# A change to a kernel

A Trainium2 kernel in Tile. Each change is traced through the code before it is run; then its result is given, and at the end why.

## The inputs

From the reference program:

~~~python
D_MODEL = 1024
BATCH = 1
SEQ = 256
DEPTH = 2
DN_HEADS = 4
DN_DK = 128
DN_DV = 128
DN_CONV = 4
DN_CHUNK = 64
DN_WIDTH = DN_HEADS * DN_DV
POOL_WINDOWS = (2, 4, 8, 16)
POOL_GROUP = 128
POOL_WIDTH = POOL_GROUP * len(POOL_WINDOWS)
SA_HEADS = 4
SA_HEAD_DIM = 128
SA_WIDTH = SA_HEADS * SA_HEAD_DIM
IDX_HEADS = 4
IDX_DIM = 64
TOPK_MAX = 256
Q_BLOCK = 128
ROPE_THETA = 10000.0
NORM_EPS = 1e-6
N_BRANCH = 3
BRANCH_WIDTH = 512
SPLIT_SIZES = (DN_WIDTH, DN_WIDTH, DN_WIDTH, DN_WIDTH, DN_HEADS, DN_HEADS,
               POOL_WIDTH, POOL_WIDTH,
               SA_WIDTH, SA_WIDTH, SA_WIDTH, SA_WIDTH, IDX_HEADS * IDX_DIM, IDX_DIM, IDX_HEADS,
               N_BRANCH * D_MODEL)
IN_WIDTH = sum(SPLIT_SIZES)
HEAD_DIM = 64
H_SB = 4
H_FOX = 4
H_MLA = 4
H_DIL = 4
N_HEADS_OUT = H_SB + H_FOX + H_MLA + H_DIL
D_MIX = N_HEADS_OUT * HEAD_DIM
MLA_Q_LORA = 256
MLA_KV_LORA = 128
MLA_NOPE = 64
MLA_ROPE = 32
MLA_V = HEAD_DIM
N_BR = len(DIL_BRANCHES)
N_GROUPS = 4
def setup_inputs(seed=0):
    out = dict(first_inputs(seed))
    for name, value in second_inputs(seed + 1).items():
        if name != "x":
            out[name + "_2"] = value
    return out
def setup_inputs(seed=0):
    import zlib
    import numpy as np
    out = dict(_drawn_inputs(seed))
    spreads = {}
    factors = {'gate_b': 7.077,
     'dn_onorm': 4.514,
     'q_norm': 8.0,
     'k_norm': 8.0,
     'b_forget_2': 8.0,
     'g_cq_2': 8.0,
     'g_ckv_2': 8.0,
     'g_head_2': 5.798,
     'b_group_2': 8.0,
     'b_expert_2': 6.697}
    for name, (base, spread) in spreads.items():
        noise = np.random.default_rng([zlib.crc32(name.encode()), seed]).standard_normal(out[name].shape)
        drawn = base * np.exp(spread * noise) if base else spread * noise
        out[name] = jnp.asarray(drawn.astype(out[name].dtype))
    for name, factor in factors.items():
        out[name] = (out[name] * factor).astype(out[name].dtype)
    return out
~~~

## The kernel

This version passes the check below. Parts that the changes do not touch are left out, as marked.

~~~python
import math
from contextlib import ExitStack, contextmanager
import numpy as np
import concourse.bass as bass
import concourse.tile as tile
from concourse import mybir
F32 = mybir.dt.float32
F32R = mybir.dt.float32r
BF16 = mybir.dt.bfloat16
I32 = mybir.dt.int32
AF = mybir.ActivationFunctionType
OP = mybir.AluOpType
AX = mybir.AxisListType
PSUM = bass.MemoryType.PSUM
T = 256
D = 1024
DEPTH = 2
NEG = -1.0e30
MARK = -3.0e38
SLOTS = 64
NE = 16
ALPHA = (2.0 * DEPTH) ** 0.25
THETA = 10000.0
TOPK = 64
MAGIC = 1597463007.0
RING = 5
OUT_ORDER = (0, 1, 4, 5, 2, 3, 6, 7)
ONE = dict(w4=14, w4s=2, w2=4, w2n=16, w2s=1, w1=14, w1s=3, hi=3, lo=3, pd=4, p=2, pn=2)
TWO = dict(w4=11, w4b=5, w2=4, w2a=5, w2b=5, w1=2, w1a=6, w1b=4, w1o=16, hi=3, lo=3, pd=2, p=1, pa=2, pb=3)
MOE = dict(w4=11, w2=6, w1=6, w=19, p=8)
def _rope(half):
    j = np.arange(half, dtype=np.float32)
    inv = (np.float32(THETA) ** (-(j / np.float32(half)))).astype(np.float32)
    ang = np.arange(T, dtype=np.float32)[:, None] * inv[None, :]
    c, s = np.cos(ang), np.sin(ang)
    lay = lambda a: a.reshape(2, 128, 2 * half).transpose(1, 0, 2).reshape(128, 4 * half)
    return lay(np.concatenate([c, c], 1)), lay(np.concatenate([-s, s], 1))
def _consts():
# ... lines 39 to 59 left out
    for s in (1, 2, 4, 8, 16, 32, 64):
        b["mt%d" % s] = ((i[:, None] // (2 * s) == i[None, :] // (2 * s)) & (i[:, None] // s % 2 == 0)
                         & (i[None, :] // s % 2 == 1)) * 1.0
    b["identb"] = np.eye(128)
    b["causal"] = np.where(i[None, :] <= i[:, None], 0.0, NEG)
    b["causal01"] = (i[None, :] <= i[:, None]) * 1.0
    b["sb_t"] = np.where(i[:, None] < i[None, :], 0.0, NEG)
# ... lines 67 to 76 left out
        cnt = np.minimum(t + 1, w).astype(np.float32)
# ... lines 78 to 81 left out
    for src, off, lst, dt in ((f, fo, fl, np.float32), (b, bo, bl, ml_dtypes.bfloat16)):
# ... lines 83 to 91 left out
_FO, _FC, _BO, _BC, _BANDA, _BANDB = _consts()
_PV = {}
_W1 = {}
_W2 = {}
def _lay_t(w):
    k, n = w.shape
    return list(w.reshape(k // 128, 128, n // 128, 128).transpose(2, 1, 0, 3).reshape(n // 128, 128, k))
def _lay_n(w, kk):
    k, n = w.shape
    c = w.reshape(k // 128, 128, n).transpose(1, 0, 2)
    return [c[:, i:i + kk].reshape(128, -1) for i in range(0, k // 128, kk)]
def _pieces(groups, index):
    out = []
    for name, ps in groups:
        index[name] = (len(out), [p.shape[1] for p in ps])
        for p in ps:
            if p.shape[1] < 1024:
                p = np.concatenate([p, np.zeros((128, 1024 - p.shape[1]), p.dtype)], 1)
            out.append(p)
    return np.stack(out)
def _first_pieces(start, n):
    widths = {i0 + j: w for i0, ws in _W1.values() for j, w in enumerate(ws)}
    return [(i, widths[i]) for i in range(start, start + n)]
def arrays(inputs):
    cols = []
    def add(name, a):
        a = np.asarray(a).reshape(-1, 128)
        _PV[name] = (sum(c.shape[0] for c in cols), a.shape[0])
        cols.append(a)
# ... lines 121 to 125 left out
    pv = np.ascontiguousarray(np.concatenate(cols, 0).T)
# ... lines 127 to 130 left out
    rv = np.ascontiguousarray(np.concatenate(rows))[None, :]
    wr = np.concatenate([inputs["w_group_2"], inputs["w_expert_2"]], axis=2)
    wr = np.ascontiguousarray(wr.reshape(DEPTH, 8, 128, 20).transpose(0, 2, 1, 3))
# ... lines 134 to 166 left out
class K:
    def __init__(self, tc, ctx, I, out, stop=None):
        self.tc, self.nc, self.I, self.out, self.stop = tc, tc.nc, I, out, stop
        nc = tc.nc
        pool = lambda name, bufs, **k: ctx.enter_context(tc.tile_pool(name=name, bufs=bufs, **k))
        self.cp = pool("const", 1)
        self.xp = pool("xp", 1)
        self.sm = pool("small", 2)
        self.ring = pool("ring", RING)
        ld = nc.sync.dma_start
        const = lambda name, n, dt=F32: self.cp.tile([128, n], dt, name=name)
        self.x = self.xp.tile([128, 2, D], F32, name="x")
        xin = I["x"][0].rearrange("(b p) d -> p b d", p=128)
        nf, nb, npv, nr = _FC.shape[1], _BC.shape[1], I["pv"].shape[1], I["rv"].shape[1]
        fc, bc, pv, rv = const("fc", nf), const("bc", nb, BF16), const("pv", npv), const("rv", nr)
        self.wr = self.cp.tile([128, DEPTH, 8, 20], F32, name="wr")
        self.early, self.loads, self.bufs = [], 0, ONE
        early = lambda n: self.early.extend(
            self.load(I["p1"][0, i, :, :w], w) for i, w in _first_pieces(len(self.early), n))
        for tb in range(2):
# ... lines 187 to 192 left out
        ld(rv, bass.AP(tensor=I["rv"].tensor, offset=I["rv"].offset, ap=[[0, 128], [1, nr]]))
# ... lines 194 to 198 left out
        self.pv = {k: pv[:, o:o + n] for k, (o, n) in _PV.items()}
        self.rv = []
# ... lines 201 to 206 left out
    def phase(self, name, bufs):
        with self.tc.tile_pool(name=name, bufs=1, reuse_waits="tile") as self.wp, \
                self.tc.tile_pool(name=name + "p", bufs=1, space=PSUM, reuse_waits="tile") as self.pp:
            self.bufs, self.sub, self.loads = bufs, "", 0
            yield
    def _t(self, tag, n, name, shape, dt):
        tag = tag + self.sub if tag + self.sub in self.bufs else tag
        t = self.wp.tile([128, n], dt, name=name, tag=tag, bufs=self.bufs[tag])
        if len(shape) < 2:
            return t
        t = t[:, :math.prod(shape)]
        letters = "abcd"[:len(shape)]
        return t.rearrange("p (%s) -> p %s" % (" ".join(letters), " ".join(letters)),
                           **dict(zip(letters[:-1], shape[:-1])))
    def w4(self, name, *shape, dt=F32):
        return self._t("w4", 1024, name, shape, dt)
    def w2(self, name, *shape, dt=F32):
        return self._t("w2", 512, name, shape, dt)
    def w1(self, name, *shape, dt=F32):
        return self._t("w1", 256, name, shape, dt)
    def big(self, name, n, dt=F32):
        ts = [self.w4(name, 4, T, dt=dt) for _ in range((n + 3) // 4)]
        return [ts[i // 4][:, i % 4] for i in range(n)]
    def s(self, name, *shape, bufs=2, dt=F32):
        return self.sm.tile([128] + list(shape), dt, name=name, bufs=bufs)
    def junk(self, n):
        return self.sm.tile([128, 256], BF16, name="junk", tag="junk" + self.sub, bufs=2)[:, :n]
    def bank(self, tag=None):
        if tag is None:
            tag = "p" + self.sub if "p" + self.sub in self.bufs else "p"
        return self.pp.tile([128, 512], F32, name=tag, tag=tag, bufs=self.bufs[tag])
    def dbank(self):
        return self.bank("pd")
    def bank4(self):
        return self.bank().rearrange("p (h n) -> p h n", h=4)
    def mm(self, out, lhsT, rhs, start, stop):
        self.nc.tensor.matmul(out, lhsT, rhs, start=start, stop=stop, skip_group_check=True)
    def mm3(self, out, lhsT, rhs, start, stop):
        self.mm(out, lhsT[0], rhs[0], start, False)
        self.mm(out, lhsT[0], rhs[1], False, False)
        self.mm(out, lhsT[1], rhs[0], False, stop)
    def tr(self, out, in_):
        n = in_.shape[0]
        self.nc.tensor.transpose(out, in_, self.c["ident"][:n, :n])
    def load(self, src, n=1024):
        more = self.bufs.get("w", 0)
        if self.loads % (RING + more) < RING:
            t = self.ring.tile([128, 1024], F32, name="w", tag="w")
        else:
            t = self.wp.tile([128, 1024], F32, name="w", tag="w", bufs=more)
        self.loads += 1
        self.nc.sync.dma_start(t[:, :n], src)
        return t[:, :n]
    def split(self, a, hi, lo):
        self.nc.scalar.copy(hi, a)
        self.nc.vector.tensor_tensor(lo, a, hi.bitcast(F32), op=OP.subtract)
    def piece(self, src, n):
        w = self.early.pop(0) if self.early else self.load(src, n)
        hi = self.wp.tile([128, 1024], F32R, name="hi", tag="hi", bufs=self.bufs["hi"])[:, :n]
        lo = self.wp.tile([128, 1024], F32R, name="lo", tag="lo", bufs=self.bufs["hi"])[:, :n]
        self.split(w, hi, lo)
        return hi, lo
    def group(self, blk, l, name):
        i0, ns = (_W1 if blk == 1 else _W2)[name]
        for j, n in enumerate(ns):
            yield self.piece(self.I["p%d" % blk][l, i0 + j, :, :n], n)
    def proj_t(self, blk, l, name, act, use, per=1):
        kk = len(act[0])
        i, ps = 0, None
        for hi, lo in self.group(blk, l, name):
            v = [a.rearrange("p (k n) -> p k n", k=kk) for a in (hi, lo)]
            for j in range(per):
# ... lines 279 to 287 left out
                i += 1
    def proj_n(self, blk, l, name, act, n, use, extra=None):
        kk = len(act[0])
        k, g, ps = 0, 0, None
# ... lines 292 to 309 left out
    def rsqrt(self, dst, a):
        V = self.nc.vector
        sh = list(a.shape)
        t = self.sm.tile(sh, F32, name="rsq_t", tag="rsq_t" + self.sub)
        h = self.sm.tile(sh, F32, name="rsq_h", tag="rsq_h" + self.sub)
        V.tensor_scalar(dst.bitcast(I32), a.bitcast(I32), -0.5, MAGIC, op0=OP.mult, op1=OP.add)
        V.tensor_scalar(h, a, -0.5, None, op0=OP.mult)
        for _ in range(3):
            V.tensor_tensor(t, dst, dst, op=OP.mult)
            V.tensor_tensor(t, t, h, op=OP.mult)
            V.scalar_tensor_tensor(dst, t, 1.5, dst, op0=OP.add, op1=OP.mult)
    def rstd(self, dst, a, scale, eps):
        self.nc.vector.tensor_scalar(a, a, scale, eps, op0=OP.mult, op1=OP.add)
        self.rsqrt(dst, a)
    def softplus(self, dst, src, shape):
        nc = self.nc
        t = self.s("sp", *shape)
        nc.scalar.activation(t, src, AF.Abs)
        nc.scalar.activation(t, t, AF.Exp, scale=-1.0)
        nc.scalar.activation(t, t, AF.Ln, bias=1.0)
        nc.vector.scalar_tensor_tensor(dst, src, 0.0, t, op0=OP.max, op1=OP.add)
    def affine(self, i, dst, ps, scale, bias):
        nc = self.nc
        if i % 2:
# ... lines 334 to 345 left out
    def transposed(self, src, name, scale=None, bias=None, keep=True, table=None):
        full = self.big(name, 8) if keep else None
        hi, lo = self.big(name + "h", 8, F32R), self.big(name + "l", 8, F32R)
        for c in range(8):
            ps = self.bank()[:, :T]
            for tb in range(2):
                self.tr(ps[:, tb * 128:(tb + 1) * 128], src[tb][:, c * 128:(c + 1) * 128])
            col = lambda a: None if a is None else a[:, c:c + 1]
            f = full[c] if keep else self.w1("trf")
            r = self.affine(c, f, ps, col(scale), col(bias))
            if c == 0 and table:
                p = self.nc.scalar.preload_act_table_set(table)
                self.tc.add_manual_dep(p.ins, r.ins.name, mybir.DependencyInfo(
                    mybir.DependencyClass.NoSync, mybir.DependencyReason.DATA), reason="table")
            self.split(f, hi[c], lo[c])
        return full, (hi, lo)
    def rope(self, dst, src, cos, sin, half):
        V = self.nc.vector
        n = src.shape[1]
        bc = lambda a: a[:, None, :].to_broadcast([128, n, a.shape[1]])
        t = self.w2("ropet")[:, :n * 2 * half].rearrange("p (n d) -> p n d", n=n)
        V.tensor_tensor(t[:, :, :half], src[:, :, half:], bc(sin[:, :half]), op=OP.mult)
        V.tensor_tensor(t[:, :, half:], src[:, :, :half], bc(sin[:, half:]), op=OP.mult)
        V.tensor_tensor(dst, src, bc(cos), op=OP.mult)
        return t
    def softmax(self, ps, scale, dst):
        V = self.nc.vector
# ... lines 373 to 393 left out
    def layer1(self, l):
        nc, I, c, b = self.nc, self.I, self.c, self.b
        V, A = nc.vector, nc.scalar
        x = self.x
        pv = {k[:-1]: v for k, v in self.pv.items() if k.endswith(str(l)) and not k[:-1].endswith("_2")}
        rv = self.rv[l]
        bank, bank4, w1, w2, w4, s = self.bank, self.bank4, self.w1, self.w2, self.w4, self.s
        tok = lambda i: slice(i * 128, (i + 1) * 128)
# ... lines 402 to 414 left out
        for tb in range(2):
            A.activation(h[tb], x[:, tb], AF.Square, accum_out=ss[:, tb:tb + 1])
        self.rstd(r, ss, 1.0 / D, 1e-6)
        for tb in range(2):
            V.tensor_scalar(h[tb], x[:, tb], r[:, tb:tb + 1], None, op0=OP.mult)
        _, hT = self.transposed(h, "hT", pv["norm_g"], keep=False)
# ... lines 421 to 441 left out
        def conv(g, i, ps):
            y = z[g][:, i]
            tap = lambda j: cw[:, j * 12 + g * 4 + i:j * 12 + g * 4 + i + 1]
            A.activation(y, ps, AF.Copy, scale=tap(3))
            for j in (2, 1, 0):
                d = 3 - j
                V.scalar_tensor_tensor(y[:, d:], ps[:, :T - d], tap(j), y[:, d:], op0=OP.mult, op1=OP.add)
        def silu2(dst, src, t):
            A.activation(t, src, AF.Tanh, scale=0.5)
            V.scalar_tensor_tensor(dst, t, 1.0, src, op0=OP.add, op1=OP.mult)
# ... lines 452 to 456 left out
        zT = lambda g, h, ch: z[g][:, h, tok(ch)]
        beta, ga, gg, ea, ng = s("beta", 2, 4), s("ga", 2, 4), s("gg", 2, 4), s("ea", 4), s("ng", 2, 4)
        A.activation(beta, ba[:, :, 0:4], AF.Tanh, scale=0.5)
        V.tensor_scalar(beta, beta, 0.5, 0.5, op0=OP.mult, op1=OP.add)
# ... lines 461 to 464 left out
        V.tensor_tensor(ng, gg, bc4(ea), op=OP.mult)
        V.tensor_scalar(gg, ng, -1.0, None, op0=OP.mult)
        self.sub = "n"
        ps = bank()
# ... lines 469 to 477 left out
        self.sub = "n"
        kt = [t4("kt0"), t4("kt1")]
        sq, sk, rq, rk = s("sq", 2, 4), s("sk", 2, 4), s("rq", 2, 4), s("rk", 2, 4)
        for g, dst in ((1, sk), (0, sq)):
# ... lines 482 to 494 left out
        V.tensor_tensor(br, beta, rk, op=OP.mult)
        V.tensor_tensor(tl, tl, rk[:, 0], op=OP.mult)
        V.scalar_tensor_tensor(nkb, eg[:, 1], -1.0, br[:, 1], op0=OP.mult, op1=OP.mult)
        V.tensor_scalar(sv, beta, 0.5, None, op0=OP.mult)
        V.tensor_scalar(rq, rq, 128.0 ** -0.5, None, op0=OP.mult)
        m4 = lambda m: (c if m in c else b)[m][:, None, :].to_broadcast([128, 4, 128])
        LT, AT, TT, TN = [], [], [], []
        for ch in range(2):
# ... lines 503 to 515 left out
            L = t4("L")
# ... lines 517 to 528 left out
            V.tensor_tensor(tn, tn, m4("ident"), op=OP.add)
            V.scalar_tensor_tensor(tt, lt, -1.0, m4("mt1"), op0=OP.mult, op1=OP.mult)
            V.tensor_tensor(tt, tt, m4("ident"), op=OP.add)
# ... lines 532 to 535 left out
        for st in (2, 4, 8, 16, 32, 64):
# ... lines 537 to 563 left out
        ps = bank4()
# ... lines 565 to 567 left out
        ps = bank4()
# ... lines 569 to 571 left out
        ps = bank4()
# ... lines 573 to 575 left out
        ps = bank4()
# ... lines 577 to 580 left out
        ps = bank4()
# ... lines 582 to 585 left out
        on = [t4("on0"), t4("on1")]
# ... lines 587 to 597 left out
        V.tensor_tensor(rq2, rq, rq, op=OP.mult)
        V.tensor_tensor(so, so, rq2, op=OP.mult)
        self.rstd(ro, so, 1.0 / 128, 1e-6)
        V.tensor_tensor(ro, ro, rq, op=OP.mult)
        V.tensor_scalar(ro, ro, 0.5, None, op0=OP.mult)
        for ch in range(2):
            V.tensor_tensor(on[ch], on[ch], ro[:, ch, :, None].to_broadcast([128, 4, 128]), op=OP.mult)
        self.sub = ""
# ... lines 606 to 630 left out
        for qb in range(2):
            S = 128 * (qb + 1)
# ... lines 633 to 675 left out
        def gates(n):
            gt[n] = self.big("gt", 8)
            pt("g%d" % n, lambda j, ps: A.activation(gt[n][j], ps, AF.Tanh, scale=0.5,
                                                     bias=hgb[:, n * 8 + j:n * 8 + j + 1]))
        def branch(n, br, last):
            act = ([br[0][:, j] for j in range(4)], [br[1][:, j] for j in range(4)])
            def use(i, ps):
                if n == 1:
                    V.scalar_tensor_tensor(mg[i], gt[n][i], 1.0, ps, op0=OP.add, op1=OP.mult)
                    return
                t = w1("mt")
                V.scalar_tensor_tensor(t, gt[n][i], 1.0, ps, op0=OP.add, op1=OP.mult)
                V.tensor_tensor(mg[i], mg[i], t, op=OP.add)
                if last:
                    self.split(mg[i], mgs[0][i], mgs[1][i])
            self.proj_t(1, l, "b%d" % n, act, use, per=2)
# ... lines 692 to 697 left out
        for qb in range(2):
# ... lines 699 to 703 left out
            mk = self.sm.tile([128, T], BF16, name=f"mk{qb}")
# ... lines 705 to 708 left out
        self.sub = "s"
        oc = (w4("och", 4, T, dt=F32R), w4("ocl", 4, T, dt=F32R))
        for h in range(4):
            pT = w2("pT")
            pst = bank()
            for qb in range(2):
                S = 128 * (qb + 1)
# ... lines 716 to 730 left out
        self.sub = ""
# ... lines 732 to 744 left out
        branch(0, oa, True)
        def use(hf, tb, ps):
            cs = slice(hf * 512, (hf + 1) * 512)
            V.scalar_tensor_tensor(x[:, tb, cs], ps, 0.5, x[:, tb, cs], op0=OP.mult, op1=OP.add)
        self.proj_n(1, l, "out", mgs, 512, use)
    def layer2(self, l, xT, xs):
        nc, I, c, b = self.nc, self.I, self.c, self.b
        V, A = nc.vector, nc.scalar
        pv = {k[:-3]: v for k, v in self.pv.items() if k.endswith("_2" + str(l))}
        rv = self.rv[l]
        bank, bank4, w1, w2, w4, s = self.bank, self.bank4, self.w1, self.w2, self.w4, self.s
        half = lambda h: slice((h % 2) * 64, (h % 2) * 64 + 64)
        tok = lambda i: slice(i * 128, (i + 1) * 128)
# ... lines 758 to 777 left out
        def heads(scale, logits, nbr=1):
            pts = []
            for j in range(2):
                pt_ = (w4("pt2")[:, :768], w2("pt1")[:, :384]) if nbr == 3 else (w2("pt")[:, :384],)
                at = lambda br: pt_[br // 2][:, (br % 2) * 384:(br % 2) * 384 + 384]
                for qb in range(2):
                    S = 128 * (qb + 1)
# ... lines 785 to 803 left out
        def weigh(g, pts, values):
            parts = []
            for j in range(2):
                lst = []
                for br, p in enumerate(pts[j]):
                    lst.append((values(j, 0, br), p[:, 0:256], 0))
                    lst.append((values(j, 1, br), p[:, 256:384], 128))
                parts.append(lst)
            pv_pair(g, parts)
        def attend(g, scale, logits, values):
            weigh(g, heads(scale, logits), values)
        sbqk = w4("sbqk", 4, T)
        pt("sbqk", lambda i, ps: A.activation(sbqk[:, i], ps, AF.Copy, scale=0.125) if i < 2
           else V.tensor_copy(sbqk[:, i], ps))
        self.sub = "a"
# ... lines 819 to 832 left out
                    V.tensor_tensor(a[:, o:o + 128], a[:, o:o + 128], c["striu"], op=OP.mult)
# ... lines 834 to 840 left out
        self.sub = ""
        vv = w4("vv", 2, 512)
        pn("vv", 512, lambda g, tb, ps: A.copy(vv[:, tb], ps))
        self.sub = "a"
# ... lines 845 to 847 left out
        self.sub = ""
# ... lines 849 to 869 left out
        self.sub = "b"
        wuq = self.load(I["w_uq_2"][l].rearrange("(k p) n -> p k n", p=128), 768).rearrange("p (k n) -> p k n", k=2)
        wkv = self.load(I["w_ukv_2"][l], 512)
        mq, mk, mv = w4("mq", 4, T), w4("mk", 4, T), w2("mv", 2, 256)
        for tb in range(2):
# ... lines 875 to 896 left out
        for hp in range(2):
            def logits(j, qb, ps, br):
                h = 2 * hp + j
                self.mm(ps, mq[0:96, h, tok(qb)], mk[0:96, h, :128 * (qb + 1)], True, False)
                self.mm(ps[:, tok(qb)], b["identb"], b["causal"], False, True)
            attend(4 + hp, 96.0 ** -0.5, logits, lambda j, i, br: mv[:, i, (2 * hp + j) * 64:(2 * hp + j) * 64 + 64])
        self.sub = ""
# ... lines 904 to 925 left out
        self.sub = "b"
        for hp in range(2):
            def logits(j, qb, ps, br):
                m = br * 2 + hp
                self.mm(ps, rot(m)[half(j), tok(qb)], rot(6 + m)[half(j), :128 * (qb + 1)], br in (0, 2), False)
                dm = b["dil%d" % br]
                self.mm(ps, b["identb"], dm[:, 128:384] if qb else dm[:, 0:128], False, br > 0)
            pts.append(heads(0.125, logits, 3))
        self.sub = ""
# ... lines 935 to 937 left out
        self.sub = "a"
# ... lines 939 to 942 left out
        for hp in range(2):
            uf = []
            for j in range(2):
# ... lines 946 to 949 left out
                uf.append(u)
            def logits(j, qb, ps, br):
                h = 2 * hp + j
                self.mm(ps, fqk[half(h), hp, tok(qb)], fqk[half(h), 2 + hp, :128 * (qb + 1)], True, False)
                if qb:
                    self.mm(ps[:, 0:128], lf[:, 0, h:h + 1].to_broadcast([128, 128]), c["stril"], False, False)
                    self.mm(ps[:, 0:128], uf[j][:, tok(1)], c["ones"], False, False)
                self.mm(ps[:, tok(qb)], uf[j][:, tok(qb)], c["stril"], False, False)
                self.mm(ps[:, tok(qb)], b["identb"], b["causal"], False, True)
            attend(2 + hp, 1.0, logits, lambda j, i, br: vv[:, i, 256 + (2 * hp + j) * 64:256 + (2 * hp + j) * 64 + 64])
        self.sub = ""
        for i in (3, 4):
            pn("d%d" % i, 512 if i < 4 else 256, use_d(i))
        self.sub = "b"
        for hp in range(2):
            def values(j, i, br):
                o = br * 256 + (2 * hp + j) * 64
                return dv[i][:, o:o + 64]
            weigh(6 + hp, pts[hp], values)
        self.sub = ""
        po = [[self.bank(t) for _ in range(2)] for t in ("pd", "pb")]
        for hf in range(2):
            for tb in range(2):
                for k in range(4):
                    self.mm(po[hf][tb][:, tok(k)], xT[hf * 4 + k][:, tok(tb)], c["alpha_i"], k == 0, False)
        pieces = self.group(2, l, "out")
        for i in range(0, 8, 2):
            for hf in range(2):
                hi, lo = next(pieces)
                v = [a.rearrange("p (k n) -> p k n", k=2) for a in (hi, lo)]
                for j in range(2):
                    f = act[OUT_ORDER[i + j]]
                    for tb in range(2):
                        self.mm3(po[hf][tb], (f[0][:, tok(tb)], f[1][:, tok(tb)]), (v[0][:, j], v[1][:, j]),
                                 False, i + j == 7)
        for hf in range(2):
            for tb in range(2):
                (A.copy if tb else V.tensor_copy)(self.x[:, tb, hf * 512:(hf + 1) * 512], po[hf][tb])
        self.norm([self.x[:, 0], self.x[:, 1]])
    def norm(self, z):
        V = self.nc.vector
        st, mv, r, nm = self.s("bst", 2, 2, 6), self.s("bmv", 2, 2), self.s("brs", 2), self.s("bnm", 1)
        for tb in range(2):
            for i in range(2):
                V.bn_stats(st[:, tb, i], z[tb][:, i * 512:(i + 1) * 512])
            V.bn_aggr(mv[:, tb], st[:, tb])
        self.rstd(r, mv[:, :, 1], 1.0, 1e-5)
        V.scalar_tensor_tensor(nm, mv[:, 1, 0:1], -1.0, r[:, 1:2], op0=OP.mult, op1=OP.mult)
        self.nc.scalar.activation(z[1], z[1], AF.Identity, scale=r[:, 1:2], bias=nm)
        V.tensor_scalar(z[0], z[0], mv[:, 0, 0:1], r[:, 0:1], op0=OP.subtract, op1=OP.mult)
    def first_of(self, eq, rev, n, name):
        V = self.nc.vector
        V.tensor_tensor(eq, eq, rev[:, None, :].to_broadcast([128, 2, n]), op=OP.mult)
        m = self.s(name, 2, bufs=1)
        V.tensor_reduce(m, eq, axis=AX.X, op=OP.max)
        V.tensor_tensor(eq, eq, m[:, :, None].to_broadcast([128, 2, n]), op=OP.is_equal)
    def moe(self, l, zh, x1):
        tc, nc, I, c, b = self.tc, self.nc, self.I, self.c, self.b
        V, A_ = nc.vector, nc.scalar
        pv = {k[:-3]: v for k, v in self.pv.items() if k.endswith("_2" + str(l))}
        rv = self.rv[l]
        bank, w1, w2, w4 = self.bank, self.w1, self.w2, self.w4
        tok = lambda i: slice(i * 128, (i + 1) * 128)
        sm = lambda name, *sh: self.s("e" + name, *sh, bufs=1)
        zs = []
        for tb in range(2):
            p = (w4("zsh", dt=F32R), w4("zsl", dt=F32R))
            self.split(zh[tb], *p)
            zs.append(p)
        lg = sm("lg", 2, 20)
        ps = bank()
        for tb in range(2):
            for k in range(8):
                self.mm(ps[:, tb * 20:tb * 20 + 20], x1[k][:, tok(tb)], self.wr[:, l, k], k == 0, k == 7)
        V.tensor_tensor(lg, ps[:, 0:40].rearrange("p (b n) -> p b n", b=2),
                        rv["b_route"][:, None, :].to_broadcast([128, 2, 20]), op=OP.add)
        g, e = lg[:, :, 0:4], lg[:, :, 4:20]
        bc = lambda a, n: a[:, :, None].to_broadcast([128, 2, n])
        gm, gs, gw = sm("gm", 2), sm("gs", 2), sm("gw", 2)
        V.tensor_reduce(gm, g, axis=AX.X, op=OP.max)
        gx, goh = sm("gx", 2, 4), sm("goh", 2, 4)
        V.tensor_tensor(goh, g, bc(gm, 4), op=OP.is_equal)
        V.tensor_tensor(gx, g, bc(gm, 4), op=OP.subtract)
        A_.activation(gx, gx, AF.Exp)
        V.tensor_reduce(gs, gx, axis=AX.X, op=OP.add)
# ... lines 1035 to 1044 left out
        V.tensor_reduce(t1, em, axis=AX.X, op=OP.max)
        V.tensor_tensor(o1, em, bc(t1, 16), op=OP.is_equal)
        self.first_of(o1, c["rev16"], 16, "f1")
        V.scalar_tensor_tensor(em, o1, MARK, em, op0=OP.mult, op1=OP.add)
        V.tensor_reduce(t2, em, axis=AX.X, op=OP.max)
        V.tensor_tensor(o2, em, bc(t2, 16), op=OP.is_equal)
        self.first_of(o2, c["rev16"], 16, "f2")
        A = sm("A", 2, 16)
        V.tensor_tensor(A, o1, o2, op=OP.add)
        ps = bank()
        self.mm(ps[:, 0:16], c["striu"], A[:, 0], True, False)
        self.mm(ps[:, 16:32], c["striu"], A[:, 1], False, False)
        self.mm(ps[:, 16:32], c["ones"], A[:, 0], False, False)
        self.mm(ps[:, 32:48], c["ones"], A[:, 0], False, False)
        self.mm(ps[:, 32:48], c["ones"], A[:, 1], False, True)
        pos, pa, cnt = sm("pos", 2, 16), sm("pa", 2, 16), sm("cnt", 16)
        V.tensor_copy(pos, ps[:, 0:32].rearrange("p (b n) -> p b n", b=2))
        V.tensor_copy(cnt, ps[:, 32:48])
        V.scalar_tensor_tensor(pa, pos, 1.0, A, op0=OP.add, op1=OP.mult)
        V.tensor_scalar(pa, pa, -1.0, None, op0=OP.add)
        Ds = []
        for tb in range(2):
            d_ = w4("D", NE, SLOTS, dt=F32R)
            V.tensor_tensor(d_, c["slot"][:, None, :].to_broadcast([128, NE, SLOTS]),
                            pa[:, tb, :, None].to_broadcast([128, NE, SLOTS]), op=OP.is_equal)
            Ds.append(d_)
        g1, g2 = sm("g1", 2), sm("g2", 2)
        V.tensor_tensor(g2, t2, t1, op=OP.subtract)
        A_.activation(g2, g2, AF.Exp)
        V.tensor_scalar(g1, g2, 1.0, None, op0=OP.add)
        V.reciprocal(g1, g1)
        V.tensor_tensor(g1, g1, gw, op=OP.mult)
        V.tensor_tensor(g2, g2, g1, op=OP.mult)
        G, G2 = sm("G", 2, 16), sm("G2", 2, 16)
        V.tensor_tensor(o1, o1, bc(g1, 16), op=OP.mult)
        V.tensor_tensor(o2, o2, bc(g2, 16), op=OP.mult)
        V.tensor_tensor(G, o1, o2, op=OP.add)
        V.scalar_tensor_tensor(G2, pos, float(SLOTS), G, op0=OP.is_ge, op1=OP.mult)
        ov = zh
        for t in ov:
            nc.gpsimd.memset(t, 0.0)
        self.overflow(l, cnt, G2, x1, ov)
        acc = [[bank() for _ in range(2)] for _ in range(2)]
        for tb in range(2):
            for hf in range(2):
                for k in range(4):
                    self.mm(acc[tb][hf][:, tok(k)], x1[hf * 4 + k][:, tok(tb)], c["alpha_i"], k == 0, False)
        for e0 in range(0, NE, 4):
            xg = self.big("xg", 8)
            for k in range(8):
                ps = bank()[:, 0:256]
                for tb in range(2):
                    d_ = Ds[tb][:, e0:e0 + 4]
                    self.mm(ps, zs[tb][0][:, tok(k)], d_, tb == 0, False)
                    self.mm(ps, zs[tb][1][:, tok(k)], d_, False, tb == 1)
                self.affine(k, xg[k], ps, pv["ln1_g"][:, k:k + 1], pv["ln1_b"][:, k:k + 1])
            for e in range(e0, e0 + 4, 2):
                hTs = []
                for e_ in (e, e + 1):
# ... lines 1104 to 1115 left out
                    for f in range(4):
                        self.tr(ps[:, f], a[:, tok(f)])
                    t = w1("t", 4, 64)
                    A_.activation(t, ps[:, :, 0:64], AF.Tanh, scale=0.5)
                    V.scalar_tensor_tensor(t, t, 1.0, ps[:, :, 0:64], op0=OP.add, op1=OP.mult)
                    hT = w1("hTe", 4, 64)
                    V.tensor_tensor(hT, t, ps[:, :, 64:128], op=OP.mult)
                    hTs.append(hT)
                gt = bank()
                pair = lambda tb: Ds[tb][:, e:e + 2].rearrange("p a n -> p (a n)").bitcast(F32)
                for tb in range(2):
                    self.tr(gt[:, tok(tb)], pair(tb))
                for tb in range(2):
                    self.mm(gt[:, 256:258], pair(tb), G[:, tb, e:e + 2], tb == 0, tb == 1)
                gT = w1("gT", dt=F32R)
                V.tensor_copy(gT, gt[:, 0:256])
                gs_ = self.s("gslot", 1)
# ... lines 1133 to 1135 left out
                for hf in range(2):
                    cs = slice(hf * 512, (hf + 1) * 512)
                    ps = self.bank()
                    for f in range(4):
                        for j in range(2):
                            self.mm(ps[j * 64:j * 64 + 64], hTs[j][:, f], wc[j][f][:, 0, cs], f == 0, f == 3)
                    yh, yl = w2("yh", dt=F32R), w2("yl", dt=F32R)
                    A_.activation(yh, ps, AF.Copy, scale=gs_)
                    V.scalar_tensor_tensor(yl, ps, gs_, yh.bitcast(F32), op0=OP.mult, op1=OP.subtract)
                    for tb in range(2):
                        self.mm(acc[tb][hf], gT[:, tok(tb)], yh, False, False)
                        self.mm(acc[tb][hf], gT[:, tok(tb)], yl, False, e == NE - 2)
        for tb in range(2):
            for hf in range(2):
                cs = slice(hf * 512, (hf + 1) * 512)
                V.tensor_tensor(ov[tb][:, cs], acc[tb][hf], ov[tb][:, cs], op=OP.add)
    def load_w(self, src, k):
        t = self.load(src.rearrange("(k p) n -> p k n", p=128) if k > 1 else src)
        return t.rearrange("p (k n) -> p k n", k=k)
    def overflow(self, l, cnt, G2, x1, ov):
        tc, nc, I = self.tc, self.nc, self.I
        V = nc.vector
        mx = self.sm.tile([128, 1], F32, name="mxc", bufs=1)
        mi = self.sm.tile([128, 1], I32, name="mxi", bufs=1)
        V.tensor_reduce(mx, cnt, axis=AX.X, op=OP.max)
        V.tensor_copy(mi, mx)
        n = nc.values_load(mi[0:1, 0:1], skip_runtime_bounds_check_because="compared only")
        scr = [self.w4("oscr", 8, 128) for _ in range(2)]
        w = self.w4("ow")
        g = self.sm.tile([128, 2, 1], F32, name="ovg", bufs=1)
        ht, y = self.w2("oht", 2, T), self.w2("oy")
        acc = [[self.bank() for _ in range(2)] for _ in range(2)]
        ps = self.bank().rearrange("p (a n) -> p a n", a=2)
        with tc.If(n > SLOTS):
            with tc.For_i(0, NE, 1) as e:
                V.tensor_copy(g, G2[:, :, bass.ds(e, 1)])
                for f in range(4):
                    for i, n_ in enumerate(("w1_2", "w3_2")):
                        src = I[n_][l][bass.ds(e, 1), :, f * 128:(f + 1) * 128]
                        nc.sync.dma_start(scr[i], src.rearrange("a (k p) n -> p (a k) n", p=128))
                        for k in range(8):
                            self.mm(ps[:, i], scr[i][:, k], x1[k], k == 0, k == 7)
                    h, t = ht[:, 0], ht[:, 1]
                    nc.scalar.activation(t, ps[:, 0], AF.Tanh, scale=0.5)
                    V.scalar_tensor_tensor(t, t, 1.0, ps[:, 0], op0=OP.add, op1=OP.mult)
                    V.tensor_tensor(h, t, ps[:, 1], op=OP.mult)
                    nc.sync.dma_start(w, I["w2_2"][l][bass.ds(e, 1), f * 128:(f + 1) * 128, :].rearrange(
                        "a p n -> p (a n)"))
                    for tb in range(2):
                        for hf in range(2):
                            self.mm(acc[tb][hf], h[:, tb * 128:(tb + 1) * 128],
                                    w[:, hf * 512:(hf + 1) * 512], f == 0, f == 3)
                for tb in range(2):
                    for hf in range(2):
                        cs = slice(hf * 512, (hf + 1) * 512)
                        V.tensor_scalar(y, acc[tb][hf], g[:, tb], 0.5, op0=OP.mult, op1=OP.mult)
                        V.tensor_tensor(ov[tb][:, cs], ov[tb][:, cs], y, op=OP.add)
    def run(self):
        nc, tc = self.nc, self.tc
        out = self.out.rearrange("(b p) d -> p b d", p=128)
        fin = lambda y: [nc.sync.dma_start(out[:, i], y[i]) for i in range(2)]
        x = self.x
        with self.phase("one", ONE):
            for l in range(DEPTH):
                self.layer1(l)
                if self.stop == ("a", l):
                    return fin([x[:, 0], x[:, 1]])
        tok = [x[:, 0], x[:, 1]]
        aff = (None, None)
        for l in range(DEPTH):
            pv = {k[:-3]: v for k, v in self.pv.items() if k.endswith("_2" + str(l))}
            with self.phase(f"two{l}", TWO):
                xT, xs = self.transposed(tok, "xT", *aff, table="natural_log_exp_and_others")
                self.layer2(l, xT, xs)
            with self.phase(f"moe{l}", MOE):
                x1 = self.chan(tok, "x1", pv["ln1_g"], pv["ln1_b"])
                if self.stop == ("m", l):
                    return self.untranspose(x1, fin)
                self.moe(l, tok, x1)
                aff = (pv["ln2_g"], pv["ln2_b"])
                self.norm(tok)
                if self.stop == ("b", l) or l + 1 == DEPTH:
                    return self.untranspose(self.chan(tok, "xT", *aff), fin)
    def chan(self, src, name, scale, bias):
        full = self.big(name, 8)
        for c in range(8):
            ps = self.bank()[:, :T]
            for tb in range(2):
                self.tr(ps[:, tb * 128:(tb + 1) * 128], src[tb][:, c * 128:(c + 1) * 128])
            self.affine(c, full[c], ps, scale[:, c:c + 1], bias[:, c:c + 1])
        return full
    def untranspose(self, xT, fin):
        y = [self.w4("y0"), self.w4("y1")]
        for tb in range(2):
            for hf in range(2):
                ps = self.bank()
                for k in range(4):
                    self.tr(ps[:, k * 128:(k + 1) * 128], xT[hf * 4 + k][:, tb * 128:(tb + 1) * 128])
                (self.nc.scalar.copy if hf else self.nc.vector.tensor_copy)(y[tb][:, hf * 512:(hf + 1) * 512], ps)
        fin(y)
def kernel(**inputs):
# ... lines 1237 to 1241 left out
    for name, a in host.items():
        aps[name] = nc.dram_tensor("in_" + name, a.shape, mybir.dt.from_np(a.dtype), kind="ExternalInput").ap()
    out = nc.dram_tensor("out_0", (1, T, D), F32, kind="ExternalOutput").ap()
# ... lines 1245 to 1249 left out
~~~

## The check

Each version is built for the chip and then run in the instruction-level simulator with its race detector on. The run must end, and the outputs must be finite and agree with the reference within bounds. A version can fail by a data race, a semaphore race, a deadlock, NaN or inf, wrong values, a read of memory that it has not written, or a refusal by the build. The simulator fills memory that was never written with NaN and refuses most reads of bytes that still belong to an earlier tile. Tile gives a tile its slot at its first write; tiles of one tag take their slots in the order in which the code first writes them, while other ready work may be reordered; a deadlock over slots is found when the kernel is built.

## Change 1, to the kernel above

~~~diff
--- before.py
+++ after.py
@@ -27,7 +27,7 @@
 OUT_ORDER = (0, 1, 4, 5, 2, 3, 6, 7)
 ONE = dict(w4=14, w4s=2, w2=4, w2n=16, w2s=1, w1=14, w1s=3, hi=3, lo=3, pd=4, p=2, pn=2)
 TWO = dict(w4=11, w4b=5, w2=4, w2a=5, w2b=5, w1=2, w1a=6, w1b=4, w1o=16, hi=3, lo=3, pd=2, p=1, pa=2, pb=3)
-MOE = dict(w4=11, w2=6, w1=6, w=19, p=8)
+MOE = dict(w4=13, w2=6, w1=6, w=17, p=4, pacc=4)
 def _rope(half):
     j = np.arange(half, dtype=np.float32)
     inv = (np.float32(THETA) ** (-(j / np.float32(half)))).astype(np.float32)
@@ -60,6 +60,8 @@
     for s in (1, 2, 4, 8, 16, 32, 64):
         b["mt%d" % s] = ((i[:, None] // (2 * s) == i[None, :] // (2 * s)) & (i[:, None] // s % 2 == 0)
                          & (i[None, :] // s % 2 == 1)) * 1.0
+    b["striub"] = (i[:, None] < i[None, :]) * 1.0
+    b["onesb"] = np.ones((128, 128))
     b["identb"] = np.eye(128)
     b["causal"] = np.where(i[None, :] <= i[:, None], 0.0, NEG)
     b["causal01"] = (i[None, :] <= i[:, None]) * 1.0
@@ -967,6 +969,17 @@
                 return dv[i][:, o:o + 64]
             weigh(6 + hp, pts[hp], values)
         self.sub = ""
+        wr = self.wr[:, l]
+        gw, cs, cb = s("gw", 8, 20, bufs=1), s("rcs", 20, bufs=1), s("rcb", 20, bufs=1)
+        V.tensor_tensor(gw, wr, pv["ln1_g"][:, :, None].to_broadcast([128, 8, 20]), op=OP.mult)
+        ps = bank()
+        for k in range(8):
+            self.mm(ps[:, 0:20], c["ones"], gw[:, k], k == 0, False)
+        for k in range(8):
+            self.mm(ps[:, 20:40], pv["ln1_b"][:, k:k + 1].to_broadcast([128, 128]), wr[:, k], False, k == 7)
+        V.tensor_copy(cs, ps[:, 0:20])
+        V.tensor_tensor(cb, ps[:, 20:40], rv["b_route"], op=OP.add)
+        self.router = gw, cs, cb
         po = [[self.bank(t) for _ in range(2)] for t in ("pd", "pb")]
         for hf in range(2):
             for tb in range(2):
@@ -984,45 +997,58 @@
                                  False, i + j == 7)
         for hf in range(2):
             for tb in range(2):
-                (A.copy if tb else V.tensor_copy)(self.x[:, tb, hf * 512:(hf + 1) * 512], po[hf][tb])
-        self.norm([self.x[:, 0], self.x[:, 1]])
-    def norm(self, z):
+                A.copy(self.x[:, tb, hf * 512:(hf + 1) * 512], po[hf][tb])
+    def norm(self, src, dst, extra=None):
         V = self.nc.vector
-        st, mv, r, nm = self.s("bst", 2, 2, 6), self.s("bmv", 2, 2), self.s("brs", 2), self.s("bnm", 1)
+        st, mv, r, nm = self.s("bst", 2, 2, 6), self.s("bmv", 2, 2), self.s("brs", 2), self.s("bnm", 2)
         for tb in range(2):
             for i in range(2):
-                V.bn_stats(st[:, tb, i], z[tb][:, i * 512:(i + 1) * 512])
+                V.bn_stats(st[:, tb, i], src[tb][i])
             V.bn_aggr(mv[:, tb], st[:, tb])
         self.rstd(r, mv[:, :, 1], 1.0, 1e-5)
-        V.scalar_tensor_tensor(nm, mv[:, 1, 0:1], -1.0, r[:, 1:2], op0=OP.mult, op1=OP.mult)
-        self.nc.scalar.activation(z[1], z[1], AF.Identity, scale=r[:, 1:2], bias=nm)
-        V.tensor_scalar(z[0], z[0], mv[:, 0, 0:1], r[:, 0:1], op0=OP.subtract, op1=OP.mult)
+        V.scalar_tensor_tensor(nm, mv[:, :, 0], -1.0, r, op0=OP.mult, op1=OP.mult)
+        if extra:
+            extra(mv[:, :, 0], r)
+        for i in range(2):
+            cs = slice(i * 512, (i + 1) * 512)
+            V.tensor_scalar(dst[0][:, cs], src[0][i], r[:, 0:1], nm[:, 0:1], op0=OP.mult, op1=OP.add)
+            self.nc.scalar.activation(dst[1][:, cs], src[1][i], AF.Identity, scale=r[:, 1:2], bias=nm[:, 1:2])
     def first_of(self, eq, rev, n, name):
         V = self.nc.vector
         V.tensor_tensor(eq, eq, rev[:, None, :].to_broadcast([128, 2, n]), op=OP.mult)
         m = self.s(name, 2, bufs=1)
         V.tensor_reduce(m, eq, axis=AX.X, op=OP.max)
         V.tensor_tensor(eq, eq, m[:, :, None].to_broadcast([128, 2, n]), op=OP.is_equal)
-    def moe(self, l, zh, x1):
+    def moe(self, l, x):
         tc, nc, I, c, b = self.tc, self.nc, self.I, self.c, self.b
         V, A_ = nc.vector, nc.scalar
         pv = {k[:-3]: v for k, v in self.pv.items() if k.endswith("_2" + str(l))}
-        rv = self.rv[l]
         bank, w1, w2, w4 = self.bank, self.w1, self.w2, self.w4
         tok = lambda i: slice(i * 128, (i + 1) * 128)
         sm = lambda name, *sh: self.s("e" + name, *sh, bufs=1)
-        zs = []
-        for tb in range(2):
-            p = (w4("zsh", dt=F32R), w4("zsl", dt=F32R))
-            self.split(zh[tb], *p)
-            zs.append(p)
+        half = lambda t: [[a[:, 0:512], a[:, 512:1024]] for a in t]
+        gw, cs, cb = self.router
         lg = sm("lg", 2, 20)
-        ps = bank()
+        zT = [w4("zT", 4, T) for _ in range(2)]
+        for k in range(0, 8, 2):
+            ps = bank().rearrange("p (a n) -> p a n", a=2)
+            for i in range(2):
+                for tb in range(2):
+                    self.tr(ps[:, i, tok(tb)], x[tb][:, tok(k + i)])
+            (V.tensor_copy if k % 4 else A_.copy)(zT[k // 4][:, k % 4:k % 4 + 2], ps)
+        pl = bank()
         for tb in range(2):
             for k in range(8):
-                self.mm(ps[:, tb * 20:tb * 20 + 20], x1[k][:, tok(tb)], self.wr[:, l, k], k == 0, k == 7)
-        V.tensor_tensor(lg, ps[:, 0:40].rearrange("p (b n) -> p b n", b=2),
-                        rv["b_route"][:, None, :].to_broadcast([128, 2, 20]), op=OP.add)
+                self.mm(pl[:, tb * 20:tb * 20 + 20], zT[k // 4][:, k % 4, tok(tb)], gw[:, k], k == 0, k == 7)
+        def logits(mu, r):
+            nmu = sm("nmu", 2)
+            V.tensor_scalar(nmu, mu, -1.0, None, op0=OP.mult)
+            for tb in range(2):
+                V.scalar_tensor_tensor(lg[:, tb], cs, nmu[:, tb:tb + 1], pl[:, tb * 20:tb * 20 + 20],
+                                       op0=OP.mult, op1=OP.add)
+                V.scalar_tensor_tensor(lg[:, tb], lg[:, tb], r[:, tb:tb + 1], cb, op0=OP.mult, op1=OP.add)
+        zh = [w4("zh"), w4("zh")]
+        self.norm(half(x), zh, logits)
         g, e = lg[:, :, 0:4], lg[:, :, 4:20]
         bc = lambda a, n: a[:, :, None].to_broadcast([128, 2, n])
         gm, gs, gw = sm("gm", 2), sm("gs", 2), sm("gw", 2)
@@ -1049,25 +1075,29 @@
         V.tensor_reduce(t2, em, axis=AX.X, op=OP.max)
         V.tensor_tensor(o2, em, bc(t2, 16), op=OP.is_equal)
         self.first_of(o2, c["rev16"], 16, "f2")
-        A = sm("A", 2, 16)
+        A = self.sm.tile([128, 2, 16], BF16, name="eA", bufs=1)
         V.tensor_tensor(A, o1, o2, op=OP.add)
         ps = bank()
-        self.mm(ps[:, 0:16], c["striu"], A[:, 0], True, False)
-        self.mm(ps[:, 16:32], c["striu"], A[:, 1], False, False)
-        self.mm(ps[:, 16:32], c["ones"], A[:, 0], False, False)
-        self.mm(ps[:, 32:48], c["ones"], A[:, 0], False, False)
-        self.mm(ps[:, 32:48], c["ones"], A[:, 1], False, True)
+        self.mm(ps[:, 0:16], b["striub"], A[:, 0], True, False)
+        self.mm(ps[:, 16:32], b["striub"], A[:, 1], False, False)
+        self.mm(ps[:, 16:32], b["onesb"], A[:, 0], False, False)
+        self.mm(ps[:, 32:48], b["onesb"], A[:, 0], False, False)
+        self.mm(ps[:, 32:48], b["onesb"], A[:, 1], False, True)
         pos, pa, cnt = sm("pos", 2, 16), sm("pa", 2, 16), sm("cnt", 16)
         V.tensor_copy(pos, ps[:, 0:32].rearrange("p (b n) -> p b n", b=2))
         V.tensor_copy(cnt, ps[:, 32:48])
         V.scalar_tensor_tensor(pa, pos, 1.0, A, op0=OP.add, op1=OP.mult)
         V.tensor_scalar(pa, pa, -1.0, None, op0=OP.add)
-        Ds = []
+        Ds = [w4("D", NE, SLOTS, dt=F32R) for _ in range(2)]
+        for e0 in range(0, NE, 4):
+            for tb in range(2):
+                V.tensor_tensor(Ds[tb][:, e0:e0 + 4], c["slot"][:, None, :].to_broadcast([128, 4, SLOTS]),
+                                pa[:, tb, e0:e0 + 4, None].to_broadcast([128, 4, SLOTS]), op=OP.is_equal)
+        zs = []
         for tb in range(2):
-            d_ = w4("D", NE, SLOTS, dt=F32R)
-            V.tensor_tensor(d_, c["slot"][:, None, :].to_broadcast([128, NE, SLOTS]),
-                            pa[:, tb, :, None].to_broadcast([128, NE, SLOTS]), op=OP.is_equal)
-            Ds.append(d_)
+            p = (w4("zsh", dt=F32R), w4("zsl", dt=F32R))
+            self.split(zh[tb], *p)
+            zs.append(p)
         g1, g2 = sm("g1", 2), sm("g2", 2)
         V.tensor_tensor(g2, t2, t1, op=OP.subtract)
         A_.activation(g2, g2, AF.Exp)
@@ -1080,15 +1110,17 @@
         V.tensor_tensor(o2, o2, bc(g2, 16), op=OP.mult)
         V.tensor_tensor(G, o1, o2, op=OP.add)
         V.scalar_tensor_tensor(G2, pos, float(SLOTS), G, op0=OP.is_ge, op1=OP.mult)
-        ov = zh
-        for t in ov:
-            nc.gpsimd.memset(t, 0.0)
-        self.overflow(l, cnt, G2, x1, ov)
-        acc = [[bank() for _ in range(2)] for _ in range(2)]
-        for tb in range(2):
-            for hf in range(2):
-                for k in range(4):
-                    self.mm(acc[tb][hf][:, tok(k)], x1[hf * 4 + k][:, tok(tb)], c["alpha_i"], k == 0, False)
+        acc = [[bank("pacc") for _ in range(2)] for _ in range(2)]
+        def residual():
+            x1 = self.chan(zh, "x1", pv["ln1_g"], pv["ln1_b"])
+            for t in x:
+                nc.gpsimd.memset(t, 0.0)
+            self.overflow(l, cnt, G2, x1, x)
+            for tb in range(2):
+                for hf in range(2):
+                    for k in range(4):
+                        self.mm(acc[tb][hf][:, tok(k)], x1[hf * 4 + k][:, tok(tb)], c["alpha_i"], k == 0, False)
+                    self.mm(acc[tb][hf], c["ident"], x[tb][:, hf * 512:(hf + 1) * 512], False, False)
         for e0 in range(0, NE, 4):
             xg = self.big("xg", 8)
             for k in range(8):
@@ -1121,6 +1153,8 @@
                     hT = w1("hTe", 4, 64)
                     V.tensor_tensor(hT, t, ps[:, :, 64:128], op=OP.mult)
                     hTs.append(hT)
+                if e == 0:
+                    residual()
                 gt = bank()
                 pair = lambda tb: Ds[tb][:, e:e + 2].rearrange("p a n -> p (a n)").bitcast(F32)
                 for tb in range(2):
@@ -1145,10 +1179,7 @@
                     for tb in range(2):
                         self.mm(acc[tb][hf], gT[:, tok(tb)], yh, False, False)
                         self.mm(acc[tb][hf], gT[:, tok(tb)], yl, False, e == NE - 2)
-        for tb in range(2):
-            for hf in range(2):
-                cs = slice(hf * 512, (hf + 1) * 512)
-                V.tensor_tensor(ov[tb][:, cs], acc[tb][hf], ov[tb][:, cs], op=OP.add)
+        self.norm(acc, x)
     def load_w(self, src, k):
         t = self.load(src.rearrange("(k p) n -> p k n", p=128) if k > 1 else src)
         return t.rearrange("p (k n) -> p k n", k=k)
@@ -1163,8 +1194,8 @@
         scr = [self.w4("oscr", 8, 128) for _ in range(2)]
         w = self.w4("ow")
         g = self.sm.tile([128, 2, 1], F32, name="ovg", bufs=1)
-        ht, y = self.w2("oht", 2, T), self.w2("oy")
-        acc = [[self.bank() for _ in range(2)] for _ in range(2)]
+        ht, t, y = self.w4("oht", 4, T), self.w1("ot"), self.w2("oy")
+        acc = [self.bank() for _ in range(2)]
         ps = self.bank().rearrange("p (a n) -> p a n", a=2)
         with tc.If(n > SLOTS):
             with tc.For_i(0, NE, 1) as e:
@@ -1175,20 +1206,21 @@
                         nc.sync.dma_start(scr[i], src.rearrange("a (k p) n -> p (a k) n", p=128))
                         for k in range(8):
                             self.mm(ps[:, i], scr[i][:, k], x1[k], k == 0, k == 7)
-                    h, t = ht[:, 0], ht[:, 1]
                     nc.scalar.activation(t, ps[:, 0], AF.Tanh, scale=0.5)
                     V.scalar_tensor_tensor(t, t, 1.0, ps[:, 0], op0=OP.add, op1=OP.mult)
-                    V.tensor_tensor(h, t, ps[:, 1], op=OP.mult)
-                    nc.sync.dma_start(w, I["w2_2"][l][bass.ds(e, 1), f * 128:(f + 1) * 128, :].rearrange(
-                        "a p n -> p (a n)"))
+                    V.tensor_tensor(ht[:, f], t, ps[:, 1], op=OP.mult)
+                for hf in range(2):
+                    cs = slice(hf * 512, (hf + 1) * 512)
+                    for f in range(0, 4, 2):
+                        src = I["w2_2"][l][bass.ds(e, 1), f * 128:(f + 2) * 128, cs]
+                        nc.sync.dma_start(w.rearrange("p (k n) -> p k n", k=2),
+                                          src.rearrange("a (k p) n -> p (a k) n", p=128))
+                        for i in range(2):
+                            for tb in range(2):
+                                self.mm(acc[tb], ht[:, f + i, tb * 128:(tb + 1) * 128],
+                                        w[:, i * 512:(i + 1) * 512], f + i == 0, f + i == 3)
                     for tb in range(2):
-                        for hf in range(2):
-                            self.mm(acc[tb][hf], h[:, tb * 128:(tb + 1) * 128],
-                                    w[:, hf * 512:(hf + 1) * 512], f == 0, f == 3)
-                for tb in range(2):
-                    for hf in range(2):
-                        cs = slice(hf * 512, (hf + 1) * 512)
-                        V.tensor_scalar(y, acc[tb][hf], g[:, tb], 0.5, op0=OP.mult, op1=OP.mult)
+                        V.tensor_scalar(y, acc[tb], g[:, tb], 0.5, op0=OP.mult, op1=OP.mult)
                         V.tensor_tensor(ov[tb][:, cs], ov[tb][:, cs], y, op=OP.add)
     def run(self):
         nc, tc = self.nc, self.tc
@@ -1208,12 +1240,12 @@
                 xT, xs = self.transposed(tok, "xT", *aff, table="natural_log_exp_and_others")
                 self.layer2(l, xT, xs)
             with self.phase(f"moe{l}", MOE):
-                x1 = self.chan(tok, "x1", pv["ln1_g"], pv["ln1_b"])
                 if self.stop == ("m", l):
-                    return self.untranspose(x1, fin)
-                self.moe(l, tok, x1)
+                    z = [self.w4("zh"), self.w4("zh")]
+                    self.norm([[a[:, 0:512], a[:, 512:1024]] for a in tok], z)
+                    return self.untranspose(self.chan(z, "x1", pv["ln1_g"], pv["ln1_b"]), fin)
+                self.moe(l, tok)
                 aff = (pv["ln2_g"], pv["ln2_b"])
-                self.norm(tok)
                 if self.stop == ("b", l) or l + 1 == DEPTH:
                     return self.untranspose(self.chan(tok, "xT", *aff), fin)
     def chan(self, src, name, scale, bias):
~~~

### Trace

1. The hunks in order.
- MOE: w4 11→13, w 19→17, PSUM p 8→4, new pacc=4.
- `_consts`: bf16 "striub" and "onesb".
- layer2: gw, cs and cb in the small pool and one p bank; the closing copies go to ScalarE and the norm leaves.
- `norm`: src/dst halves, an `extra` callback.
- moe: zT (2 w4), folded router logits, zh (2 w4), bf16 A, D before zs, `residual()` called at e == 0, final `self.norm(acc, x)`.
- overflow: oht moves to w4, ot to w1, two acc banks, w loaded by halves.
- run: new calls.

2. MOE banks: p=4 plus pacc=4 is 8 banks, the Trainium skill's count per partition. w4+w stays at 30 slots of 4 KiB, so the phase pool does not grow. Two bf16 128-column constants add 512 B; gw adds 640 B. No total can be formed from the printed lines.

3. Constants: the new names join `b` and are read as `b["striub"]`, `b["onesb"]`. The packing lines are left out; they loop over `b` as a whole. A holds 0 or 1 and counts stay at or below 256, exact with bf16 operands and fp32 accumulation. Both matmul operands are bf16.

4. Router constants in layer2. Is the second group safe in the same bank? The first matmul has start at k=0 on columns 0:20, clearing the bank's bits; columns 20:40 start with False, so k=0 overwrites and k=1..7 add. `pv["ln1_g"]` uses the same key rule as moe's pv. The [128,1] broadcast as lhsT has the form of `lf[:, 0, h:h + 1].to_broadcast`. bank() with sub "" takes p (one buffer), and both reads of it precede other use. Legal.

5. Router algebra: x1 = (z−mu)·r·g + b, so logits = r·(z·gw − mu·cs) + b·wr + b_route. The code forms cs·(−mu)+pl, then ·r + cb. That agrees. The later rebinding of `gw`, and of `cs` in the hf loop, comes after `logits` was called within norm, so the closure still sees the router's cs. Each scalar_tensor_tensor has one PSUM tensor input (pl).

6. zT: k=0,2,4,6 fill `zT[k // 4][:, k % 4:k % 4 + 2]`, that is 0:2 and 2:4 of each tile; all eight chunks are written before the pl matmuls. The pl groups at columns 0:20 and 20:40 run one after the other; the second start clears bits but not data, and the first group is finished.

7. norm: `half(x)` gives 512-wide halves, and acc gives full banks. nm is now [128,2], written for both columns before use. z·r + (−mu·r) equals the old formula. dst zh is fully written, cs 0:512 and 512:1024. In the final norm, x is overwritten after its identity matmuls have read it; Tile orders that.

8. The acc sum: alpha·x1 by four column blocks with start only at k=0, then ident times x over 512 columns with False, where all bits are set, so it adds. The expert products follow, and stop comes at e=14. residual() runs before the first yh matmul into acc. The replaced final tensor_tensor is covered by the ident matmul.

9. p banks during residual: the e=0 pair's banks have been read into hT by then. chan rotates. Overflow needs acc 2 plus ps 1 = 3 of 4. It fits. w1: two hTe plus ot is 3 of 6. w2: oy.

10. w4 slots: is 13 enough? First writes in order: zT 2, zh 2 (4), D 2 (6), zs 4 (10), xg 2 (12), x1 2, oscr 2, oht 1, ow 1. zT frees after the pl matmuls, so x1 gets slots. zh's last readers are the split and chan's transposes, so it frees before overflow.

11. What is still needed when the If runs? D is read by `pair(tb)` and at every later e0. zs is read by the e0=4, 8, 12 gathers. xg of e0=0 holds four experts in its 256 columns, and e=2,3 still need both tiles. x1 is read inside the overflow and by the alpha_i matmuls. That is 2+4+2+2 = 10. Three slots remain for oscr[0], oscr[1], oht, ow: four tiles, 14 in all.

12. Could e=2,3 run first and free xg? Their `bank()` tiles have tag p, first written after the overflow's acc and ps in code order, and tiles of one tag keep that order. An If is scheduled as one unit, so they cannot slip inside it. The e0=4 gathers, which would move zs on, also come after. xg, zs and D therefore stay.

13. Could ow take an oscr slot? Within one trip, oscr's last read (f=3, k=7) precedes w's first write, so straight-line code would free a slot. But scr, w and ht are created before `with tc.For_i(0, NE, 1) as e:`, and the body runs 16 times: trip 1 writes oscr again after trip 0 wrote w. A tile made outside the loop and used in it may have to keep its place until the loop ends, as its next-trip accesses follow `w`'s. On that reading oscr[0], oscr[1] and oht take the last three slots, and w's DMA waits for a release that only comes after the loop, or after e=2, both behind w. If the builder instead released oscr inside the body, 13 would just suffice. The printed lines do not show which.

14. Comparison with the count before: x1 2 + zs 4 + D 2 + oscr 2 + ow 1 = 11, exactly w4=11, with oht in w2 and xg written later. The change adds xg 2 and oht 1 to what is live at the overflow, three tiles, while the constant rises by two.

15. The rest of overflow: h is written as `ht[:, f]` for f=0..3 before the w2 stage; w is [128,2,512] from rows f*128..(f+2)*128; start at f+i=0, stop at 3; y scales by g·0.5 per half. Values agree. For weight loads the ring plus 17 gives 22 slots; the weight-load lines are among those left out, so nothing is concluded there.

16. Weighing: values, PSUM groups and names close. The one open place is the w4 tag: 14 tiles live against 13 slots at the overflow, with every release behind the blocked write. The escape needs in-loop reuse of a tile created outside the loop. The forecast is a deadlock over slots found at build, with a pass as the alternative.

Verdict before the run: it deadlocks (chance of passing: 37 in 100).

### Result

The version deadlocked.

~~~text
DeadlockException: Deadlock detected!
Tile oscr_9891 (needed by I-9901, BassTileConditionalBlock from kernel.py::1200) is waiting for a slot of tag 'w4' of pool 'moe0' (bufs=13); only 10 of that tag's slots are held (by D_9668, D_9669, x1_9844, x1_9845, xg_9704, xg_9705, zsh_9678, zsh_9682, zsl_9679, zsl_9683), but this control-flow block can't start until as many are free as its body uses.
Tile w_10164 (needed by I-10165, InstDMACopy from kernel.py::260) is waiting for a slot of tag 'w' (without tag= or offset=, a tile's tag is its name) of pool 'moe0' (bufs=17); all of that tag's slots are held by w_10057, w_10059, w_10061, w_10063, w_10065, w_10067, w_10113, w_10115, w_10117, w_10119, w_10121, w_10152, w_10154, w_10156, w_10158, w_10160, w_10162.
Tile w_10215 (needed by I-10216, InstDMACopy from kernel.py::260) is waiting for a slot of tag 'w' (without tag= or offset=, a tile's tag is its name) of pool 'ring' (bufs=5); all of that tag's slots are held by w_10069, w_10071, w_10107, w_10109, w_10111.
If the tiles on a line above must be live at the same time, raise bufs= for their tag or give some of them another tag.
  line 1277, in kernel: with tile.TileContext(nc) as tc, ExitStack() as ctx:
~~~

## Trying a fix

Steps 11, 13 and 14 found it: the message's ten held `w4` tiles (two D, four zs, two xg, two x1) leave three of 13, while the block needs four for two `oscr`, `oht` and `ow`. The repair supplies a fourteenth; one `w` slot pays for it.

~~~diff
--- before.py
+++ after.py
@@ -28,5 +28,5 @@
 ONE = dict(w4=14, w4s=2, w2=4, w2n=16, w2s=1, w1=14, w1s=3, hi=3, lo=3, pd=4, p=2, pn=2)
 TWO = dict(w4=11, w4b=5, w2=4, w2a=5, w2b=5, w1=2, w1a=6, w1b=4, w1o=16, hi=3, lo=3, pd=2, p=1, pa=2, pb=3)
-MOE = dict(w4=13, w2=6, w1=6, w=17, p=4, pacc=4)
+MOE = dict(w4=14, w2=6, w1=6, w=16, p=4, pacc=4)
 def _rope(half):
     j = np.arange(half, dtype=np.float32)
~~~

Ten held plus four needed is exactly 14, so the block can start. Both tags hold tiles of 4 KiB, so 14 + 16 = 30 slots keep the pool's size. Weight loads get 5 + 16 = 21 slots; the two `w` lines of the message look like waits behind the block, although some loads are left out. Wrong values hidden by the deadlock remain possible, but are less likely than a pass. Chance of passing: 86 in 100.

The patched version passed the check.

The patched version passed, so 14 slots of `w4` and 16 of `w` were enough for the check; it was not run on a chip. The patch cures the fault and keeps the whole change. It gives up one weight slot, 22 to 21, and so some room to load ahead. Splitting `oht` into two `w2` tiles would bring the need down to 13, but part of what holds `w2` there is left out, and it was not run.

## Why change 1 failed

A conditional block is scheduled as one unit, and here it starts only when `w4` has as many free slots as there are `w4` tiles first written in its body, four; the build's message points to this rule. In the kernel before the change the overflow ran before any `xg` existed and `oht` was in `w2`, so 2 + 4 + 2 + 3 = 11 met `w4=11`.

On a chip. The build stops while the instructions are being ordered, so no program exists and nothing reaches a chip.

The trace in hindsight. The trace's forecast was right; steps 11 and 14 decided it.

Step 13 has the mechanism slightly wrong: "oscr[0], oscr[1] and oht take the last three slots, and w's DMA waits". None of the three is taken: the whole block waits with three slots still free.

The doubt in step 13, that 13 would suffice if `oscr` were released inside the body, is settled: the slots are counted before the block starts. Step 15 left the weight slots open because of left-out lines. Their waits were followers of the blocked overflow, since the patched version passed with one `w` slot fewer.

Step 5 overstates one point that does not bear on the result: of the two `scalar_tensor_tensor` forms, only the first reads `pl` in PSUM. The second reads `lg` and `cb` and has no PSUM input.

To carry over. When a change moves a conditional block later or adds a tile to its body, add every tile of the tag still live there to the tiles of that tag that are first written inside the body, and compare the sum with the tag's bufs. A live tile that the body only reads, as `x1` here, is counted once.
